# A change to a kernel

A Trainium2 kernel in raw Bass. Each change is traced through the code before it is run; then its result is given, and at the end why.

## The inputs

From the reference program:

~~~python
D_MODEL = 1024
BATCH = 1
SEQ = 256
DEPTH = 2
N_MIXERS = 4
RMS_EPS = 1e-6
HEAD_DIM = 64
N_BUCKETS = 32
MAX_DISTANCE = 1024
N_BIAS_HEADS = D_MODEL // HEAD_DIM
POOL_WINDOWS = (2, 4, 8, 16)
N_POOL_GROUPS = len(POOL_WINDOWS)
POOL_GROUP = D_MODEL // N_POOL_GROUPS
DIL_PAIRS = ((128, 1), (512, 4), (2048, 16))
DIL_HEADS = D_MODEL // HEAD_DIM
DIFF_HEADS = D_MODEL // (2 * HEAD_DIM)
Q_BLOCK = 128
GQA_Q_HEADS = D_MODEL // HEAD_DIM
GQA_KV_HEADS = 4
GQA_WINDOW = 128
D_FF = 7 * D_MODEL // 2
N_EXPERTS = 8
TOP_K = 2
kernel_name = "hybrid_interleaved_encoder"
_drawn_inputs = setup_inputs
def setup_inputs(seed: int = 0) -> dict:
    key = jax.random.key(seed)
    ks = jax.random.split(key, 24)
    f32 = jnp.float32
    def nrm(k, shape, scale):
        return jax.random.normal(k, shape, f32) * scale
    n_a = len(range(0, DEPTH, N_MIXERS))
    n_b = len(range(1, DEPTH, N_MIXERS))
    n_c = len(range(2, DEPTH, N_MIXERS))
    n_d = len(range(3, DEPTH, N_MIXERS))
    n_f = len(range(0, DEPTH, 2))
    n_m = len(range(1, DEPTH, 2))
    D = D_MODEL
    n_dil = len(DIL_PAIRS)
    gqa_cols = (GQA_Q_HEADS + 2 * GQA_KV_HEADS) * HEAD_DIM
    return {
        "x": nrm(ks[0], (BATCH, SEQ, D), 1.0),
        "rel_bias": nrm(ks[1], (N_BUCKETS, N_BIAS_HEADS), 0.5),
        "norm_mix": 1.0 + nrm(ks[2], (DEPTH, D), 0.1),
        "norm_ffn": 1.0 + nrm(ks[3], (DEPTH, D), 0.1),
        "norm_final": 1.0 + nrm(ks[4], (D,), 0.1),
        "a_w_in": nrm(ks[5], (n_a, D, D), D ** -0.5),
        "a_w_group": nrm(ks[6], (n_a, N_POOL_GROUPS, POOL_GROUP, POOL_GROUP), POOL_GROUP ** -0.5),
        "a_scale": 1.0 + nrm(ks[7], (n_a, D), 0.1),
        "a_w_out": nrm(ks[8], (n_a, D, D), D ** -0.5),
        "b_w_in": nrm(ks[9], (n_b, D, n_dil * 3 * DIL_HEADS * HEAD_DIM), D ** -0.5),
        "b_w_out": nrm(ks[10], (n_b, DIL_HEADS * HEAD_DIM, D), (DIL_HEADS * HEAD_DIM) ** -0.5),
        "c_w_in": nrm(ks[11], (n_c, D, 3 * D), D ** -0.5),
        "c_lambda": nrm(ks[12], (n_c, 4, HEAD_DIM), 0.1),
        "c_subln": 1.0 + nrm(ks[13], (n_c, 2 * HEAD_DIM), 0.1),
        "c_w_out": nrm(ks[14], (n_c, D, D), D ** -0.5),
        "d_w_in": nrm(ks[15], (n_d, D, gqa_cols), D ** -0.5),
        "d_sink": nrm(ks[16], (n_d, GQA_Q_HEADS), 1.0),
        "d_w_out": nrm(ks[17], (n_d, GQA_Q_HEADS * HEAD_DIM, D), (GQA_Q_HEADS * HEAD_DIM) ** -0.5),
        "f_w_gate_up": nrm(ks[18], (n_f, D, 2 * D_FF), D ** -0.5),
        "f_w_down": nrm(ks[19], (n_f, D_FF, D), D_FF ** -0.5),
        "m_router": nrm(ks[20], (n_m, D, N_EXPERTS), D ** -0.5),
        "m_w_gate_up": nrm(ks[21], (n_m, N_EXPERTS, D, 2 * D_FF), D ** -0.5),
        "m_w_down": nrm(ks[22], (n_m, N_EXPERTS, D_FF, D), D_FF ** -0.5),
    }
def setup_inputs(seed=0):
    import zlib
    import numpy as np
    out = dict(_drawn_inputs(seed))
    spreads = {}
    factors = {}
    for name, (base, spread) in spreads.items():
        noise = np.random.default_rng([zlib.crc32(name.encode()), seed]).standard_normal(out[name].shape)
        drawn = base * np.exp(spread * noise) if base else spread * noise
        out[name] = __import__('jax').numpy.asarray(drawn.astype(out[name].dtype))
    for name, factor in factors.items():
        out[name] = (out[name] * factor).astype(out[name].dtype)
    return out
~~~

## The kernel

This version passes the check below. Parts that the changes do not touch are left out, as marked.

~~~python
import functools
from contextlib import ExitStack
import concourse.bass as bass
from concourse import mybir
P = 128
RAW = 9
# ... lines 7 to 12 stand in the diff
NT = S // P
KD = D // P
FF = 3584
KF = FF // P
SLABS = FF // 512
HD = 64
HEADS = 16
HH = HEADS // 2
WIDE = S + P
E = 8
CAP = 128
HALF_CAP = 64
LOW = 4
# ... lines 26 to 28 left out
SHIFT = 1000.0
# ... lines 30 to 42 left out
FFN_TILES = DOWN + 2 * DT
T_ATT = T_FFN + FFN_TILES
HALF_TILES = 20
T_MOE = T_ATT + 2 * HALF_TILES
# ... lines 47 to 49 left out
RANK_OF_SLOT = (-1, 0, LOW, 1, LOW + 1, 2, LOW + 2, 3)
def count(i, per, plus=0):
    if isinstance(i, int):
        return i * per + plus
    register, step, first = i
    return register * (step * per) + (first * per + plus)
def one(i):
    return slice(i, i + 1) if isinstance(i, int) else bass.ds(count(i, 1), 1)
def after(i):
    return i + 1 if isinstance(i, int) else (i[0], i[1], i[2] + 1)
def encoder(nc, x_in, rel_bias, gains_t, norm_ffn, norm_final, a_w_in, a_w_group, a_scale, a_w_out,
            b_w_in, b_w_out, f_w_gate_up, f_w_down, m_router, m_w_gate_up, m_w_down,
            c_ident, c_pool, c_bucket, c_band, c_class, c_tri, c_iota, c_tab, c_dump, out):
    with ExitStack() as ctx:
        sem = lambda name: ctx.enter_context(nc.semaphore(name))
# ... lines 65 to 69 left out
        def place(name, shape, dt, parts=P):
            n = 4
            for s in shape:
                n *= s
            t = nc.alloc_sbuf_tensor_at(name, [parts] + list(shape), dt, offset=top[0])
            top[0] += (n + 31) // 32 * 32
            assert top[0] <= limit, (name, top[0] - limit)
            return t
        at_raw = top[0]
        raw = place("raw", [RAW, 2048], F32)
        top[0] = at_raw
        wlo = place("wlo", [RAW, 2048], F32R)
# ... lines 82 to 93 left out
        ident = place("ident", [P], F32)
        band = place("band", [NT, S], F32)
        classes = place("classes", [P], F32)
        tri = place("tri", [2, P], F32)
        iota = place("iota", [2 * P + 16], F32)
        scaleT = place("scaleT", [KD], F32)
        router = place("router", [KD, E], F32)
        routg = place("routg", [KD, E], F32)
        rdiag = place("rdiag", [NT, P], F32)
# ... lines 103 to 108 stand in the diff
        rstd_swapped = place("rstd_swapped", [2], F32)
        rank_item = place("rank_item", [NT, ITEMS], F32)
        gate_item = place("gate_item", [NT, ITEMS], F32)
        ids = place("ids", [16], I32)
        at_hn = top[0]
        hn = place("hn", [NT, D], F32)
# ... lines 115 to 147 left out
        raw_more = place("raw_more", [MORE, 2048], F32)
        top[0] = at_more
        wlo_more = place("wlo_more", [MORE, 2048], F32R)
# ... lines 151 to 197 left out
        raw_full = [sem(f"raw_full{i}") for i in range(RAW + MORE)]
        back_full = sem("back_full")
        over_full = [sem(f"over_full{i}") for i in range(OVER_RAW)]
        hi_done, lo_done, tile_used = sem("hi_done"), sem("lo_done"), sem("tile_used")
# ... lines 202 to 228 left out
        hn_out, e_full, acc_done, x_back = sem("hn_out"), sem("e_full"), sem("acc_done"), sem("x_back")
# ... lines 230 to 233 left out
        y_hi, y_lo, sc_psum, x_added = sem("y_hi"), sem("y_lo"), sem("sc_psum"), sem("x_added")
# ... lines 235 to 237 left out
        gdiag_ready = sem("gdiag_ready")
        right_psum, left_gained = sem("right_psum"), sem("left_gained")
        C_IDENT, C_GAINT, C_BUCKET, C_RELB, C_POOL, C_SCALE, C_BAND, C_CLASS, C_TRI, C_IOTA, C_ROUTER, C_GAIN3, C_GAIN4, C_TAB, C_DUMP = range(15)
        CONST = [
            (ident[:], c_ident), (gainT[:], gains_t), (bucket[:], c_bucket), (relb[:], rel_bias),
# ... lines 243 to 271 left out
        def tile_source(t):
# ... lines 273 to 279 left out
            if t < T_MOE:
# ... lines 281 to 294 left out
        def in_order(t, item):
            return t + item * FFN_TILES
        T_MORE = -(-T_MOE // RAW) * RAW
        def ring(t):
            return t % RAW if t < T_MORE else (t - T_MORE + RAW) % (RAW + MORE)
        fills = [0] * (RAW + MORE)
        filled, before_it = [], []
        owner = [None] * (RAW + MORE)
        for t in range(T_MOE + E * FFN_TILES):
# ... lines 304 to 307 left out
        def slots(t, item=0):
            if isinstance(item, int):
                t = in_order(t, item)
                return ring(t), t % HI
            return (t - T_MOE) % OVER_RAW, (t - T_MOE) % HI
        def full_count(t, item):
            if isinstance(item, int):
                t = in_order(t, item)
                return raw_full[ring(t)], 16 * filled[t]
            t -= T_MOE
            register, step, _ = item
            loads = len(range(t % OVER_RAW, FFN_TILES, OVER_RAW))
            return over_full[t % OVER_RAW], count((register, step, 0), 16 * loads, 16 * (t // OVER_RAW + 1))
        def used_count(t, item, depth):
            if isinstance(item, int):
                return max(in_order(t, item) - depth + 1, 0)
            return count(item, FFN_TILES, max(t - depth + 1, T_MOE))
        def free_count(t, item):
            if isinstance(item, int):
                last = before_it[in_order(t, item)]
                return T_MOE - 1 if last is None else last + 1
            return used_count(t, item, OVER_RAW)
        raw_of = lambda r: raw[:, r] if r < RAW else raw_more[:, r - RAW]
        wlo_of = lambda r: wlo[:, r] if r < RAW else wlo_more[:, r - RAW]
        def make_hi(act, t, item=0):
            r, h = slots(t, item)
            act.wait_ge(*full_count(t, item))
            if t >= HI:
                act.wait_ge(tile_used, used_count(t, item, HI))
            nc.scalar.activation(whi[:, h], raw_of(r), ACT.Copy).then_inc(hi_done, 1)
        def make_lo(dve, t, item=0):
# ... lines 339 to 344 stand in the diff
        def backward(t, first, width):
            return bass.AP(t[:].tensor, first + 511, [[width, P], [-1, 512]])
        def wblk_backward(t, b, item=0):
            r, h = slots(t, item)
            low = backward(wlo, r * 2048 + b * 512, RAW * 2048) if r < RAW else backward(
                wlo_more, (r - RAW) * 2048 + b * 512, MORE * 2048)
            return backward(whi, h * 2048 + b * 512, HI * 2048), low
# ... lines 352 to 355 left out
        def tok(h, l, kb, tb):
            return h[:, kb, tb * P:tb * P + P], l[:, kb, tb * P:tb * P + P]
# ... lines 358 to 363 left out
        def _(sp):
            for a in range(3):
                load_x(sp, a, 0)
            for b in range(4):
                sp.dma_start(raw[:, 0, b * 512:b * 512 + 512],
# ... lines 369 to 371 left out
            def load(t):
                if t >= RAW:
                    sp.wait_ge(tile_used, t - RAW + 1)
                if t == T_GROUP:
                    dst = raw[:, slots(t)[0]].rearrange("p (b n) -> p b n", n=256)
                    src = a_w_group[0].rearrange("g (c p) n -> p (g c) n", p=P)
                else:
                    dst = raw[:, slots(t)[0]].rearrange("p (k n) -> p k n", n=512)
                    src = tile_source(t).rearrange("(k p) n -> p k n", p=P)
                sp.dma_start(dst, src).then_inc(full_count(t, 0)[0], 16)
            def load_expert(t, n, e, by_half=False):
                t_all = T_MOE + t
# ... lines 384 to 388 left out
                dst = raw_of(slots(t_all, n)[0])
                if by_half and t == FFN_TILES - 1:
                    for b in range(4):
                        sp.dma_start(dst[:, b * 512:b * 512 + 512], src[:, b]).then_inc(
                            last_full[b] if b < 3 else full_count(t_all, n)[0], 16)
                    return
                if by_half and t == FFN_TILES - 2:
                    for b in range(2):
                        sp.dma_start(dst[:, b * 1024:b * 1024 + 1024].rearrange("p (k n) -> p k n", n=512),
                                     src[:, 2 * b:2 * b + 2]).then_inc(pre_full if b == 0 else full_count(t_all, n)[0], 16)
# ... lines 399 to 401 left out
                elif t < DOWN or by_half:
                    dst = dst.rearrange("p (k n) -> p k n", n=512)
                sp.dma_start(dst, src).then_inc(full_count(t_all, n)[0], 16)
# ... lines 405 to 413 left out
            for t in range(1, T_MOE):
                load(t)
                for half in range(2):
                    t0 = T_ATT + half * HALF_TILES
                    for late in range(2):
                        if t == t0 + 10 + 6 * late:
                            load_rev(4 * half + 2 * late)
                            load_rev(4 * half + 2 * late + 1)
# ... lines 422 to 426 left out
            for t in range(FFN_TILES, FFN_TILES + CUT):
# ... lines 428 to 430 left out
            for n in range(1, E):
                for t in range(CUT, FFN_TILES):
                    load_expert(t, n, e, n == E - 1)
                if n < E - 1:
                    e = expert(one(n + 2))
                    for t in range(FFN_TILES, FFN_TILES + CUT):
# ... lines 437 to 439 left out
            with sp.Fori(0, OVER) as m:
                with sp.If(m < m_last):
                    sp.wait_ge(hn_out, 32)
                    sp.wait_ge(tile_used, count((m, 1, E), FFN_TILES, T_MOE))
                    sp.dma_start(raw[:, OVER_RAW].rearrange("p (t d) -> p t d", t=NT),
# ... lines 445 to 455 left out
        def _(pool):
# ... lines 457 to 506 left out
            for n in range(E - 1):
# ... lines 508 to 512 left out
                pool.wait_ge(y_hi, 2 * n + 2)
# ... lines 514 to 524 left out
        def _(pe):
            def tile_ready(t, item=0):
                pe.wait_ge(lo_done, count(item, FFN_TILES, t + 1))
            def turn_x(n, kh):
# ... lines 529 to 532 left out
                for b, bank in ((0, G), (1, U)) if kh == 0 else ((2, T), (3, X)):
                    for kk in range(2):
                        for tb in range(NT):
                            mm = pe.transpose(bank[:, kk * S + tb * P:kk * S + tb * P + P],
                                              x[:, tb, (2 * b + kk) * P:(2 * b + kk + 1) * P], ident[:])
                    mm.then_inc(tx_psum, 1)
            def tok_turned(h, l, kb, tb):
                return (h[:, kb, 64:64 + P], l[:, kb, 64:64 + P]) if tb == 0 else (xwh[:, kb], xwl[:, kb])
            def dense(t0, xh, xl, kbs, banks, after=(), amid=None, rows=tok):
                done = 0
                for n, ks in enumerate(kbs):
                    tile_ready(t0 + n)
                    for tb in range(NT):
                        if amid is not None and n == 0 and tb == 1:
                            amid()
                        for b, kb in enumerate(ks):
                            mm = mm3(pe, backward(banks[tb], 0, 512), rows(xh, xl, kb, tb), wblk_backward(t0 + n, b),
# ... lines 550 to 564 left out
            for b in range(4):
                pe.wait_ge(*((first_lo, b + 1) if b < 3 else (lo_done, 1)))
                for tb, bank in enumerate((G, U)):
                    mm = mm3(pe, backward(bank, 0, 512), tok(xTh, xTl, b, tb), wblk_backward(0, b), start=b == 0, stop=False)
# ... lines 569 to 573 left out
            for tb, bank in enumerate((G, U)):
                for b in range(4):
                    mm = mm3(pe, backward(bank, 0, 512), tok(xTh, xTl, 4 + b, tb), wblk_backward(1, b), start=False, stop=b == 3)
# ... lines 577 to 612 left out
            for j in range(SLABS):
# ... lines 614 to 616 left out
                if j == 0:
                    dense(t, xTh, xTl, KH, (G, S0), [lambda: pe.wait_ge(tx_lo, 8)], amid=lambda: turn_x(1, 1))
# ... lines 619 to 652 left out
            for half in range(2):
# ... lines 654 to 674 left out
                def project(n, tb, blocks):
                    tile_ready(t0 + 18 + n)
                    for b in blocks:
                        mm = mm3(pe, backward(((G, U), (Y0, Y1))[n][tb], 0, 512), tok(oTh, oTl, b, tb), wblk_backward(t0 + 18 + n, b),
                                 start=b == 0, stop=b == 3)
                    return mm
                for s in range(9):
                    n = half * 9 + s
                    banks = sets[s % 2]
# ... lines 684 to 691 left out
                    if s % 3 == 2:
                        dense(t0 + 2 * s, xTh, xTl, KH, banks, [lambda: scores(0)] if s == 8 else (),
                              rows=tok_turned if s == 8 else tok)
                        continue
                    for kh in range(2):
                        tile_ready(t0 + 2 * s + kh)
                        for cb in range(4):
# ... lines 699 to 702 left out
                            if n == 0 and kh == 1 and cb == 2:
# ... lines 704 to 707 left out
                                for a in range(2):
                                    mm = pe.matmul(S1[64 * a:64 * a + 64, S:S + 2], ident[:, 64 - 64 * a:P - 64 * a], rstd,
                                                   start=True, stop=True)
                                mm.then_inc(rcols_psum, 1)
                            for b in range(4):
                                kb = 4 * kh + b
                                h_, l_ = wblk(t0 + 2 * s + kh, b)
                                mm = mm3(pe, banks[cb][:, 0:S], (h_[:, cb * P:cb * P + P], l_[:, cb * P:cb * P + P]),
                                         (xTh[:, kb], xTl[:, kb]), start=kb == 0, stop=kb == KD - 1)
# ... lines 717 to 719 left out
                for p in range(HH // 2):
# ... lines 721 to 723 left out
                    for unit in range(4):
# ... lines 725 to 730 left out
                        for c in range(3):
                            mm = pe.transpose(tbanks[n % 3][:, c * P:c * P + P], logit[:, (2 * p + odd) % 4, qt, c * P:c * P + P],
                                              ident[:])
# ... lines 734 to 764 left out
            def route(kbs):
                for kb in kbs:
                    for tb in range(NT):
                        mm = pe.matmul((S0, S1)[tb][:, 0:E], xT[:, kb, tb * P:tb * P + P], routg[:, kb],
                                       start=kb == 0, stop=kb == KD - 1)
# ... lines 770 to 788 left out
            def gather(rows):
                for r, bank in enumerate((G, U, T, X)):
                    for kk in range(2):
                        kb = 2 * r + kk
                        for tb in range(NT):
                            mm = pe.matmul(bank[:, kk * P:kk * P + P], rows[:, tb, kb * P:kb * P + P],
# ... lines 795 to 804 left out
            def turn_tokens(n):
                width = HALF_CAP if n % 2 == 0 else P
                pe.wait_ge(e_full, 16 * n + 16)
                for b, bank in enumerate((G, U)):
                    for kk in range(4):
                        kb = 4 * b + kk
                        mm = pe.transpose(bank[:, kk * P:kk * P + width], e_tok[0:width, kb * P:kb * P + P],
                                          ident[0:width, 0:width])
# ... lines 813 to 817 left out
            def tokens_ready(n, q, direct=None):
# ... lines 819 to 821 left out
                elif q % 2 == 0:
# ... lines 823 to 835 left out
            def turn_sel():
                for tb in range(NT):
                    pe.transpose(Y1[:, tb * P:tb * P + P], sel[:, tb, :].bitcast(F32), ident[:])
# ... lines 839 to 846 left out
            def x_right(tb):
                pe.matmul((G, U)[tb][:], ident[:], x[:, tb, 512:D], start=True, stop=False, skip_group_check=True)
# ... lines 849 to 852 left out
            def full_item(n, k, amid=lambda g: None, late=lambda: None, before_down=lambda: None, direct=None):
                def product(t, xh, xl, banks):
                    tile_ready(T_MOE + t, n)
                    for s, blk, kb, stop in blocks_of(t, False):
                        mm = mm3(pe, backward(banks[s], 0, 512), (xh[:, kb], xl[:, kb]), wblk_backward(T_MOE + t, blk, n),
                                 start=kb == 0, stop=stop)
                    mm.then_inc(tile_used, 1)
                def turn(j):
                    bank = (T, X)[j % 2]
                    pe.wait_ge(h_ready, count(k, SLABS, PAIRS0 + j + 1))
                    if j >= 2:
                        pe.wait_ge(ht_lo, count(k, SLABS, PAIRS0 + j - 1))
                    for c in range(4):
                        mm = pe.transpose(bank[:, c * P:c * P + P], hidden_block(up_rows(j), c), ident[:])
                    mm.then_inc(ht_psum, 1)
                for g in range(PAIRS):
                    if g >= 1:
                        pe.wait_ge(silu_done, count(k, SLABS, PAIRS0 + 2 * g))
                    for q in range(4):
                        if g == 0:
                            tokens_ready(n, q, direct)
                        product(8 * g + q, eTh, eTl, (G, S0))
                        if g >= 1 and q in (1, 2):
                            turn(2 * g - 3 + q)
                    amid(g)
                    for q in range(4):
                        product(8 * g + 4 + q, eTh, eTl, (U, S1))
                pe.wait_ge(silu_done, count(k, SLABS, PAIRS0 + 2 * PAIRS))
                product(SINGLE, eTh, eTl, (G,))
                product(SINGLE + 1, eTh, eTl, (G,))
                turn(2 * PAIRS - 2)
                amid(PAIRS)
                product(SINGLE + 2, eTh, eTl, (U,))
                turn(2 * PAIRS - 1)
                product(SINGLE + 3, eTh, eTl, (U,))
                before_down()
                for qn in range(2 * DT):
                    pe.wait_ge(ht_lo, count(k, SLABS, PAIRS0 + qn // 2 + 1))
                    product(DOWN + qn, hTh, hTl, (Y0, Y1))
                    if qn == 3:
                        turn(SLABS - 1)
                    if qn == 5:
                        late()
            def half_item(n, k, amid=lambda g: None, late=lambda: None, by_half=False, before_down=lambda: None):
                def product(t, xs, banks):
                    if not by_half or t < FFN_TILES - 2:
                        tile_ready(T_MOE + t, n)
                    for s, blk, kb, stop in blocks_of(t, by_half):
                        if by_half and t == FFN_TILES - 2 and blk == 0:
                            pe.wait_ge(pre_lo, 1)
                        if by_half and t == FFN_TILES - 2 and blk == 2:
                            tile_ready(T_MOE + t, n)
                        if by_half and t == FFN_TILES - 1 and blk < 3:
# ... lines 906 to 911 stand in the diff
                    mm.then_inc(tile_used, 1)
                def turn(j):
                    bank = (T, X)[j % 2]
                    pe.wait_ge(gate_copied, count(k, SLABS, j + 1))
                    pe.wait_ge(up_copied, count(k, SLABS, j + 1))
                    if j >= 2:
# ... lines 918 to 923 left out
                for g in range(PAIRS):
# ... lines 925 to 932 left out
                    amid(g)
# ... lines 934 to 939 left out
                amid(PAIRS)
# ... lines 941 to 944 left out
                for t in range(DOWN, FFN_TILES):
# ... lines 946 to 954 left out
                    if t == DOWN + (10 if by_half else 5):
                        late()
            def ahead_of(n):
                def amid(g):
# ... lines 959 to 961 left out
                    if g == PAIRS:
                        pe.wait_ge(pick_ready, n + 2)
                        if n >= 1:
                            pe.wait_ge(y_hi, 2 * n)
                        idx_rows(n + 1)
                return dict(amid=amid, late=lambda: turn_tokens(n), before_down=lambda: pe.wait_ge(from_ready, n + 1))
            full_item(0, 0, direct=0, **ahead_of(0))
            pe.wait_ge(fold_ready, 1)
            for r in range(LOW - 1):
                half_item(2 * r + 1, r, **ahead_of(2 * r + 1))
# ... lines 972 to 977 stand in the diff
                pe.wait_ge(selT_ready, 1)
                pe.wait_ge(y_lo, 1)
                spread_left()
            half_item(E - 1, LOW - 1, last_amid, last_spread, by_half=True)
            pe.wait_ge(y_hi, 2 * E)
            spread_right()
            pe.wait_ge(ids_ready, 2)
            m_last = pe.value_load(ids[0:1, 0:1], min_val=0, max_val=OVER)
            with pe.Fori(0, OVER) as m:
                with pe.If(m < m_last):
# ... lines 988 to 990 left out
                    gather(raw[:, OVER_RAW].rearrange("p (t d) -> p t d", t=NT))
                    full_item((m, 1, E), (m, 1, LOW), functools.partial(last_amid, item=(m, 1, 1)), direct=(m, 1, 1),
                              late=lambda: [x_right(tb) for tb in (1, 0)])
# ... lines 994 to 996 left out
                    pe.wait_ge(y_hi, count((m, 1, 0), 2, 2 * E + 2))
# ... lines 998 to 1001 left out
        def _(act):
# ... lines 1003 to 1005 left out
            def copy(dst, src, s, scale=1.0):
                return nc.scalar.activation(dst, src, ACT.Copy, scale=scale).then_inc(s, 1)
            def root(n):
                nc.scalar.activation(small[:, 9:10], ident[:, 0:1], ACT.Sqrt)
# ... lines 1010 to 1015 left out
            def cut_x(n, kh):
                for b, bank in ((0, G), (1, U)) if kh == 0 else ((2, T), (3, X)):
                    act.wait_ge(tx_psum, 4 * n + b + 1)
                    for kk in range(2):
                        kb = 2 * b + kk
                        last = nc.scalar.activation(xTh[:, kb], bank[:, kk * S:kk * S + S], ACT.Copy,
                                                    scale=gainT[:, n, kb:kb + 1])
                    last.then_inc(tx_hi, 1)
            def ahead(t):
                make_hi(act, t + CUT)
# ... lines 1026 to 1028 left out
            nc.scalar.activation(small[:, 8:9], yTh[:, 0, 0:1].bitcast(F32), ACT.Copy)
# ... lines 1030 to 1033 left out
            for b in range(4):
                act.wait_ge(first_full[b], 16)
                sl = slice(b * 512, b * 512 + 512)
                nc.scalar.activation(whi[:, 0, sl], raw[:, 0, sl], ACT.Copy).then_inc(*((first_hi, 1) if b < 3 else (hi_done, 1)))
# ... lines 1038 to 1057 left out
            for g, bank in enumerate((G, U, Y0, Y1)):
# ... lines 1059 to 1062 left out
                for db in range(2):
                    last = nc.scalar.activation(yTh[:, 2 * g + db, :], bank[:, db * S:db * S + S], ACT.Copy,
# ... lines 1065 to 1102 left out
            for half in range(2):
# ... lines 1104 to 1110 left out
                for s in range(9):
# ... lines 1112 to 1115 left out
                    if s % 3 == 2:
                        act.wait_ge(tile_used, t0 + 2 * s + 2)
                        if s == 2:
                            for tb in range(NT):
                                last = nc.scalar.activation(v[:, tb, 0], sets[s % 2][tb][:], ACT.Copy, scale=rstd[:, tb:tb + 1])
                        else:
                            if s == 8:
                                act.wait_ge(swap_done, 1)
                            for a, rows in enumerate((slice(0, 64), slice(64, P))):
                                to, by = (v[rows, 0, 1 + a], rstd[rows, 0:1]) if s == 5 else (v[rows, a, 2 - a], rstd_swapped[rows, a:a + 1])
                                last = nc.scalar.activation(to, sets[s % 2][0][rows, :], ACT.Copy, scale=by)
# ... lines 1127 to 1152 left out
            nc.scalar.activation(small[:, 9:10], ident[:, 0:1], ACT.Sqrt)
# ... lines 1154 to 1157 left out
            for b, bank in enumerate((G, U, T)):
                act.wait_ge(tx_psum, 12 + b + 1)
                copy(xT[:, 2 * b:2 * b + 2].rearrange("p k s -> p (k s)"), bank[:], xt_act)
                if b == 1:
                    ahead(T_MOE - 1)
# ... lines 1163 to 1176 left out
            nc.scalar.activation(small[:, 10:11], ident[:, 0:1], ACT.Silu)
# ... lines 1178 to 1182 left out
            def cut_next(n, half):
                for b, bank in enumerate((G, U)):
                    act.wait_ge(ga_psum, 2 * n + 1 + b)
                    if half:
                        copy(eTh[:, 4 * b:4 * b + 4, 0:HALF_CAP], bank[:].rearrange("p (k t) -> p k t", k=4)[:, :, 0:HALF_CAP],
                             ga_hi)
                    else:
                        copy(eTh[:, 4 * b:4 * b + 4].rearrange("p k t -> p (k t)"), bank[:], ga_hi)
            def y_scaled(n, summed, h):
                act.wait_ge(tile_used, count(n, FFN_TILES, T_MOE + FFN_TILES))
                act.wait_ge(slot_ready, count(n, 1, 1))
                act.wait_ge(acc_done, summed)
                copy(y_out[:, h * 512:h * 512 + 512], (Y0, Y1)[h][:], y_hi, scale=slot[:, 0:1])
            def y_left(n, tiles=FFN_TILES):
                act.wait_ge(tile_used, count(n, FFN_TILES, T_MOE + tiles))
                copy(yh[:, 0:512], Y0[:], y_hi)
            def y_right(n):
                act.wait_ge(tile_used, count(n, FFN_TILES, T_MOE + FFN_TILES))
                copy(y_out[:, 512:D], Y1[:], y_hi)
            def pre_tile_hi(t, n):
                r, h = slots(t, n)
                act.wait_ge(tile_used, used_count(t, n, HI))
                act.wait_ge(pre_full, 16)
                nc.scalar.activation(whi[:, h, 0:1024], raw_of(r)[:, 0:1024], ACT.Copy).then_inc(pre_hi, 1)
                act.wait_ge(*full_count(t, n))
                nc.scalar.activation(whi[:, h, 1024:2048], raw_of(r)[:, 1024:2048], ACT.Copy).then_inc(hi_done, 1)
            def last_tile_hi(t, n):
                r, h = slots(t, n)
                act.wait_ge(tile_used, used_count(t, n, HI))
                for b in range(4):
                    act.wait_ge(*((last_full[b], 16) if b < 3 else full_count(t, n)))
                    sl = slice(b * 512, b * 512 + 512)
                    nc.scalar.activation(whi[:, h, sl], raw_of(r)[:, sl], ACT.Copy).then_inc(last_hi if b < 3 else hi_done, 1)
            def turned_sel(n):
                act.wait_ge(selT_psum, n)
                nc.scalar.activation(selT[:].rearrange("p t s -> p (t s)"), Y1[:, 0:S], ACT.Copy)
                copy(rcols[:], Y1[:, S:2 * S], selT_ready)
            def full_item(n, k, y_cut, late=lambda: None, alone=False, amid=lambda g: None):
                def ahead(*tiles):
                    for t in tiles:
                        if not alone or t + CUT < FFN_TILES:
                            make_hi(act, T_MOE + t + CUT, n)
                def silu(j):
                    last_tile = 8 * (j // 2) + 4 if j < 2 * PAIRS else SINGLE + 2
                    act.wait_ge(tile_used, count(n, FFN_TILES, T_MOE + last_tile))
                    act.wait_ge(h_ready, count(k, SLABS, PAIRS0 + max(j - 1, 0)))
                    nc.scalar.activation(gate_rows(j), (G, S0)[j % 2][:], ACT.Silu).then_inc(silu_done, 1)
                def hidden_hi(j):
                    act.wait_ge(ht_psum, count(k, SLABS, PAIRS0 + j + 1))
                    copy(hTh[:, 4 * j:4 * j + 4].rearrange("p c t -> p (c t)"), (T, X)[j % 2][:], ht_hi)
                for g in range(PAIRS):
                    t, a, b = 8 * g, 2 * g, 2 * g + 1
                    ahead(t, t + 1, t + 2)
                    if g >= 1:
                        hidden_hi(a - 2)
                    ahead(t + 3)
                    amid(g)
                    silu(a)
                    if g >= 1:
                        hidden_hi(a - 1)
                    ahead(t + 4)
                    silu(b)
                    ahead(t + 5, t + 6, t + 7)
                ahead(SINGLE, SINGLE + 1)
                silu(SLABS - 1)
                hidden_hi(SLABS - 3)
                ahead(SINGLE + 2, SINGLE + 3)
                hidden_hi(SLABS - 2)
                ahead(DOWN, DOWN + 1, DOWN + 2, DOWN + 3, DOWN + 4)
                hidden_hi(SLABS - 1)
                ahead(DOWN + 5, DOWN + 6)
                late()
# ... lines 1255 to 1264 stand in the diff
                        elif not by_half or t + CUT < FFN_TILES:
                            make_hi(act, T_MOE + t + CUT, n)
                def copy_gate(j):
                    last_tile = 8 * (j // 2) + 4 if j < 2 * PAIRS else SINGLE + 2
                    act.wait_ge(tile_used, count(n, FFN_TILES, T_MOE + last_tile))
                    if j >= 2:
                        act.wait_ge(jt_psum, count(k, SLABS, j - 1))
                    copy(gate_rows(j), (G, S0)[j % 2][:], gate_copied)
                def copy_up(j):
                    last_tile = 8 * (j // 2) + 8 if j < 2 * PAIRS else DOWN
                    act.wait_ge(tile_used, count(n, FFN_TILES, T_MOE + last_tile))
                    copy(up_rows(j), (U, S1)[j % 2][:], up_copied)
                def slab_silu(j):
                    act.wait_ge(jt_psum, count(k, SLABS, j + 1))
                    nc.scalar.activation(tsilu[:, j % 2], (T, X)[j % 2][:, 0:256], ACT.Silu).then_inc(jt_silu, 1)
                def slab_hi(j):
                    act.wait_ge(jt_mul, count(k, SLABS, j + 1))
# ... lines 1282 to 1288 stand in the diff
                    if g >= 1:
                        slab_silu(a - 1)
                    amid(g)
                    copy_gate(a)
                    ahead(t + 4)
                    if g >= 1:
                        slab_hi(a - 2)
# ... lines 1296 to 1325 left out
                if by_half:
                    y_cut(0)
                else:
                    late()
                ahead(*range(DOWN + 7, DOWN + 12))
                if by_half:
                    late()
                ahead(DOWN + 12, DOWN + 13)
# ... lines 1334 to 1344 stand in the diff
                if g == 0:
                    turned_sel(1)
            def last_split(h):
# ... lines 1348 to 1354 stand in the diff
                    for t in range(CUT):
                        make_hi(act, T_MOE + t, (m, 1, E))
                    cut_tokens((m, 1, 1))
                    def over_amid(g):
                        if g == 0:
                            turned_sel(count((m, 1, 0), 1, 2))
                    def over_split(h):
# ... lines 1362 to 1364 left out
                    full_item((m, 1, E), (m, 1, LOW), over_split, alone=True, amid=over_amid)
# ... lines 1366 to 1368 left out
            nc.scalar.activation(small[:, 9:10], ident[:, 0:1], ACT.Sqrt)
# ... lines 1370 to 1380 left out
        def _(dve):
# ... lines 1382 to 1397 left out
            def cut_x(n, kh):
                for b, bank in ((0, G), (1, U)) if kh == 0 else ((2, T), (3, X)):
                    dve.wait_ge(tx_hi, 4 * n + b + 1)
                    for kk in range(2):
                        kb = 2 * b + kk
                        last = nc.vector.scalar_tensor_tensor(xTl[:, kb], bank[:, kk * S:kk * S + S], gainT[:, n, kb:kb + 1],
                                                              xTh[:, kb].bitcast(F32), ALU.mult, ALU.subtract)
                    last.then_inc(tx_lo, 1)
            def ahead(t):
                make_lo(dve, t + CUT)
            def add_x(n, banks):
                for tb in range(NT):
                    sl = x[:, tb, n * 512:n * 512 + 512]
                    last = nc.vector.tensor_tensor(sl, banks[tb][:], sl, ALU.add)
# ... lines 1412 to 1416 left out
            for b in range(4):
                dve.wait_ge(*((first_hi, b + 1) if b < 3 else (hi_done, 1)))
                sl = slice(b * 512, b * 512 + 512)
                nc.vector.tensor_tensor(wlo[:, 0, sl], raw[:, 0, sl], whi[:, 0, sl].bitcast(F32),
                                        ALU.subtract).then_inc(*((first_lo, 1) if b < 3 else (lo_done, 1)))
# ... lines 1422 to 1490 left out
            for tb in range(NT):
                last = nc.vector.tensor_scalar(rdiag[:, tb], ident[:], rstd[:, tb:tb + 1], None, ALU.mult)
# ... lines 1493 to 1607 left out
            def pick(table, n, slots):
                for tb in range(NT):
                    last = nc.vector.tensor_scalar(sel[:, tb], slots, table(tb, n), None, ALU.is_equal)
# ... lines 1611 to 1620 left out
            ahead(T_MOE - 1)
            def gates_by_expert():
                nc.vector.tensor_tensor(fold[:], ident[:, 0:HALF_CAP], ident[:, HALF_CAP:P], ALU.add).then_inc(fold_ready, 1)
# ... lines 1624 to 1708 left out
            def cut_next(n, half):
                for b, bank in enumerate((G, U)):
                    dve.wait_ge(ga_hi, 2 * n + 1 + b)
                    ks = slice(4 * b, 4 * b + 4)
                    if half:
                        lo(eTh[:, ks, HALF_CAP:P], bank[:].rearrange("p (k t) -> p k t", k=4)[:, :, 0:HALF_CAP],
                           eTh[:, ks, 0:HALF_CAP], ga_lo)
                    else:
                        f = lambda t: t[:, ks].rearrange("p k t -> p (k t)")
                        lo(f(eTl), bank[:], f(eTh), ga_lo)
            def y_low(n):
                dve.wait_ge(y_hi, count(n, 2, 1))
                lo(yl[:, 0:512], Y0[:], yh[:, 0:512], y_lo)
            def pre_tile_lo(t, n):
                r, h = slots(t, n)
# ... lines 1724 to 1726 left out
                dve.wait_ge(hi_done, t + FFN_TILES * n + 1)
                nc.vector.tensor_tensor(wlo_of(r)[:, 1024:2048], raw_of(r)[:, 1024:2048], whi[:, h, 1024:2048].bitcast(F32),
                                        ALU.subtract).then_inc(lo_done, 1)
            def last_tile_lo(t, n):
                r, h = slots(t, n)
                for b in range(4):
                    dve.wait_ge(*((last_hi, b + 1) if b < 3 else (hi_done, t + FFN_TILES * n + 1)))
                    sl = slice(b * 512, b * 512 + 512)
                    nc.vector.tensor_tensor(wlo_of(r)[:, sl], raw_of(r)[:, sl], whi[:, h, sl].bitcast(F32),
                                            ALU.subtract).then_inc(last_lo if b < 3 else lo_done, 1)
            def gate_diagonal(column):
                for tb in range(NT):
                    last = nc.vector.tensor_scalar(rdiag[:, tb], ident[:], gate_item[:, tb, column], None, ALU.mult)
# ... lines 1740 to 1748 left out
            def routed(n, summed, half):
                def amid(t):
# ... lines 1751 to 1759 left out
                return dict(amid=amid, late=lambda: cut_next(n, half))
            def full_item(n, k, amid=lambda t: None, late=lambda: None, y_cut=lambda: None, alone=False):
                def ahead(*tiles):
                    for t in tiles:
                        if not alone or t + CUT < FFN_TILES:
                            make_lo(dve, T_MOE + t + CUT, n)
                        amid(t)
                def hidden_lo(j):
                    dve.wait_ge(ht_hi, count(k, SLABS, PAIRS0 + j + 1))
                    f = lambda t: t[:, 4 * j:4 * j + 4].rearrange("p c t -> p (c t)")
                    lo(f(hTl), (T, X)[j % 2][:], f(hTh), ht_lo)
                def mul(j):
                    last_tile = 8 * (j // 2) + 8 if j < 2 * PAIRS else DOWN
                    dve.wait_ge(tile_used, count(n, FFN_TILES, T_MOE + last_tile))
                    dve.wait_ge(silu_done, count(k, SLABS, PAIRS0 + j + 1))
                    dve.wait_ge(ht_psum, count(k, SLABS, PAIRS0 + max(j - 1, 0)))
                    nc.vector.tensor_tensor(up_rows(j), (U, S1)[j % 2][:], gate_rows(j), ALU.mult).then_inc(h_ready, 1)
                for g in range(PAIRS):
                    t, a, b = 8 * g, 2 * g, 2 * g + 1
                    ahead(t, t + 1, t + 2)
                    if g >= 1:
                        hidden_lo(a - 2)
                    ahead(t + 3, t + 4)
                    if g >= 1:
                        hidden_lo(a - 1)
                    ahead(t + 5, t + 6)
                    mul(a)
                    ahead(t + 7)
                    mul(b)
                ahead(SINGLE, SINGLE + 1)
                hidden_lo(SLABS - 3)
                ahead(SINGLE + 2, SINGLE + 3)
                hidden_lo(SLABS - 2)
                mul(SLABS - 1)
                ahead(DOWN, DOWN + 1, DOWN + 2, DOWN + 3, DOWN + 4)
                hidden_lo(SLABS - 1)
                ahead(DOWN + 5, DOWN + 6)
                late()
                ahead(*range(DOWN + 7, DOWN + 14))
                y_cut()
# ... lines 1800 to 1806 stand in the diff
                        elif not by_half or t + CUT < FFN_TILES:
                            make_lo(dve, T_MOE + t + CUT, n)
                        amid(t)
                def slab_mul(j):
                    dve.wait_ge(jt_silu, count(k, SLABS, j + 1))
                    if j >= 2:
                        dve.wait_ge(jt_lo, count(k, SLABS, j - 1))
# ... lines 1814 to 1853 left out
                if by_half:
                    y_cut()
                else:
                    late()
                ahead(*range(DOWN + 7, DOWN + 12))
                if by_half:
                    late()
# ... lines 1861 to 1864 left out
            def first_amid(t):
                direct["amid"](t)
                if t in aside:
                    aside[t]()
            full_item(0, 0, first_amid, direct["late"])
            for r in range(LOW - 1):
                half_item(2 * r + 1, r, **routed(2 * r + 1, 48 * r + 64, False))
                full_item(2 * r + 2, r + 1, **routed(2 * r + 2, 48 * r + 96, True))
# ... lines 1873 to 1880 left out
            half_item(E - 1, LOW - 1, last_gates, late=last_add, y_cut=functools.partial(y_low, E - 1), by_half=True)
            with dve.Fori(0, OVER) as m:
                with dve.If(m < m_last):
# ... lines 1884 to 1887 left out
                    for t in range(CUT):
                        make_lo(dve, T_MOE + t, (m, 1, E))
# ... lines 1890 to 1894 left out
                    full_item((m, 1, E), (m, 1, LOW), y_cut=functools.partial(y_low, (m, 1, E)), alone=True)
# ... lines 1896 to 1918 left out
def constants():
# ... lines 1920 to 1938 left out
    slots = np.where(np.arange(P) < CAP, np.arange(P) + SHIFT, -1.0)
    iota = np.concatenate([slots, np.arange(8), np.arange(P) % HALF_CAP + SHIFT, RANK_OF_SLOT]).astype(np.float32)
# ... lines 1941 to 1944 left out
    return {"ident": np.eye(P, dtype=np.float32), "pool": pool, "bucket": bucket, "band": band,
# ... lines 1946 to 1968 left out
~~~

## The check

Each version is built for the chip and then run in the instruction-level simulator with its race detector on. The run must end, and the outputs must be finite and agree with the reference within bounds. A version can fail by a data race, a semaphore race, a deadlock, NaN or inf, wrong values, a read of memory that it has not written, or a refusal by the build. The simulator fills memory that was never written with NaN and refuses most reads of bytes that still belong to an earlier tile.

## Change 1, to the kernel above

~~~diff
--- before.py
+++ after.py
@@ -7,6 +7,7 @@
 HI = 4
 CUT = 3
 OVER_RAW = 7
+WHOLE = 3
 MORE = 2
 D = 1024
 S = 256
@@ -103,6 +104,7 @@
         rcols = place("rcols", [S], F32)
         small = place("small", [16], F32)
         ss, ms, std, rstd = (small[:, 2 * i:2 * i + 2] for i in range(4))
+        marks = place("marks", [2], F32)
         nmin = place("nmin", [4, 2], F32)
         rsum = place("rsum", [4, 2], F32)
         rinv = place("rinv", [4, 2], F32)
@@ -339,6 +341,16 @@
             r, h = slots(t, item)
             dve.wait_ge(hi_done, count(item, FFN_TILES, t + 1))
             nc.vector.tensor_tensor(wlo_of(r), raw_of(r), whi[:, h].bitcast(F32), ALU.subtract).then_inc(lo_done, 1)
+        def whole_hi(act, t, n):
+            act.wait_ge(*full_count(t, n))
+            nc.scalar.activation(marks[:, 0:1], ident[:, 0:1], ACT.Copy).then_inc(hi_done, 1)
+        def whole_lo(dve, t, n):
+            dve.wait_ge(hi_done, count(n, FFN_TILES, t + 1))
+            nc.vector.tensor_copy(marks[:, 1:2], ident[:, 0:1]).then_inc(lo_done, 1)
+        def raw_backward(t, b, n):
+            r = slots(t, n)[0]
+            return backward(raw, r * 2048 + b * 512, RAW * 2048) if r < RAW else backward(
+                raw_more, (r - RAW) * 2048 + b * 512, MORE * 2048)
         def wblk(t, b):
             r, h = slots(t)
             return whi[:, h, b * 512:b * 512 + 512], wlo_of(r)[:, b * 512:b * 512 + 512]
@@ -906,6 +918,10 @@
                             pe.wait_ge(last_lo, blk + 1)
                         if by_half and t == FFN_TILES - 1 and blk == 3:
                             tile_ready(T_MOE + t, n)
+                        if t == WHOLE:
+                            mm = pe.matmul(backward(banks[s], 0, 512), xs[:, kb].bitcast(F32), raw_backward(T_MOE + t, blk, n),
+                                           start=kb == 0, stop=stop)
+                            continue
                         w = wblk_backward(T_MOE + t, blk, n)
                         pe.matmul(backward(banks[s], 0, 512), xs[:, kb], w[0], start=kb == 0, stop=False)
                         mm = pe.matmul(backward(banks[s], 0, 512), xs[:, kb], w[1], start=False, stop=stop)
@@ -972,6 +988,8 @@
                 full_item(2 * r + 2, r + 1, **ahead_of(2 * r + 2))
             def last_amid(g, item=0):
                 if g == 0:
+                    if isinstance(item, int):
+                        pe.wait_ge(y_hi, 2 * (E - 1))
                     pe.wait_ge(gdiag_ready, after(item) if isinstance(item, int) else count(item, 1, 1))
                     turn_sel()
             def last_spread():
@@ -1255,10 +1273,12 @@
                 ahead(*range(DOWN + 7, DOWN + 14))
                 y_cut(0)
                 y_cut(1)
-            def half_item(n, k, y_cut, late=lambda: None, by_half=False, amid=lambda g: None):
+            def half_item(n, k, y_cut, late=lambda: None, by_half=False, amid=lambda g: None, y_before=lambda h: None):
                 def ahead(*tiles):
                     for t in tiles:
-                        if by_half and t + CUT == FFN_TILES - 1:
+                        if t + CUT == WHOLE:
+                            whole_hi(act, T_MOE + t + CUT, n)
+                        elif by_half and t + CUT == FFN_TILES - 1:
                             last_tile_hi(T_MOE + t + CUT, n)
                         elif by_half and t + CUT == FFN_TILES - 2:
                             pre_tile_hi(T_MOE + t + CUT, n)
@@ -1282,7 +1302,11 @@
                     copy(hTh[:, 4 * j:4 * j + 4, 0:HALF_CAP], th[:, j % 2].rearrange("p (c t) -> p c t", c=4), jt_hi)
                 for g in range(PAIRS):
                     t, a, b = 8 * g, 2 * g, 2 * g + 1
-                    ahead(t, t + 1, t + 2)
+                    ahead(t, t + 1)
+                    if g == 0:
+                        y_before(0)
+                        y_before(1)
+                    ahead(t + 2)
                     if g >= 1:
                         slab_silu(a - 2)
                     ahead(t + 3)
@@ -1334,11 +1358,14 @@
                 if not by_half:
                     y_cut(0)
                 y_cut(1)
-            full_item(0, 0, functools.partial(y_scaled, 0, 48), lambda: cut_next(0, True))
+            not_yet = lambda h: None
+            y_before = functools.partial(y_scaled, 0, 48)
+            full_item(0, 0, not_yet, lambda: cut_next(0, True))
             for r in range(LOW - 1):
                 low, high = 2 * r + 1, 2 * r + 2
-                half_item(low, r, functools.partial(y_scaled, low, 48 * r + 64), lambda: cut_next(low, False))
-                full_item(high, r + 1, functools.partial(y_scaled, high, 48 * r + 96), lambda: cut_next(high, True))
+                half_item(low, r, functools.partial(y_scaled, low, 48 * r + 64), lambda: cut_next(low, False), y_before=y_before)
+                y_before = functools.partial(y_scaled, high, 48 * r + 96)
+                full_item(high, r + 1, not_yet, lambda: cut_next(high, True))
             act.wait_ge(ids_ready, 2)
             m_last = act.value_load(ids[0:1, 0:1], min_val=0, max_val=OVER)
             def last_amid(g):
@@ -1348,7 +1375,7 @@
                 if h == 0:
                     act.wait_ge(acc_done, 48 + 48 * LOW - 32)
                     y_left(E - 1, DOWN + DT)
-            half_item(E - 1, LOW - 1, last_split, by_half=True, amid=last_amid)
+            half_item(E - 1, LOW - 1, last_split, by_half=True, amid=last_amid, y_before=y_before)
             with act.Fori(0, OVER) as m:
                 with act.If(m < m_last):
                     y_right((m, 1, E - 1))
@@ -1800,7 +1827,9 @@
             def half_item(n, k, amid=lambda t: None, late=lambda: None, y_cut=lambda: None, by_half=False):
                 def ahead(*tiles):
                     for t in tiles:
-                        if by_half and t + CUT == FFN_TILES - 1:
+                        if t + CUT == WHOLE:
+                            whole_lo(dve, T_MOE + t + CUT, n)
+                        elif by_half and t + CUT == FFN_TILES - 1:
                             last_tile_lo(T_MOE + t + CUT, n)
                         elif by_half and t + CUT == FFN_TILES - 2:
                             pre_tile_lo(T_MOE + t + CUT, n)
~~~

### Trace

**Step 1. The diff in order.**
- `WHOLE = 3`: new constant.
- `marks`: new `[P, 2]` F32 SBUF buffer.
- `whole_hi` / `whole_lo`: token ops on ACT and DVE that step `hi_done` / `lo_done`; `raw_backward` views `raw` / `raw_more`.
- PE `half_item.product`: tile 3 uses one fp32 matmul per block on raw bytes.
- PE `last_amid`: new wait `y_hi >= 14` for the integer item.
- ACT `half_item`: `y_before` parameter, tile 3 through `whole_hi`, and two `y_before` calls between `ahead(1)` and `ahead(2)` at g = 0.
- ACT driver: the full items' `y_scaled` (Y0/Y1 to `y_out`) moves into the next half item.
- DVE `half_item`: tile 3 through `whole_lo`.

**Step 2. Are the raw bytes intact when PE reads them?** `raw` and `wlo` share bytes: `top[0] = at_raw` precedes `wlo`, and the same is done for `wlo_more`. A normal tile is overwritten in place by `make_lo`. For tile 3 neither ACT nor DVE writes it, so the slot keeps the fp32 weights. The order is DMA, then `act.wait_ge(*full_count(t, n))`, `hi_done`, `dve.wait_ge(hi_done, ...)`, `lo_done`, then `tile_ready(T_MOE + t, n)`. `by_half` keeps that wait too, since 3 < FFN_TILES - 2. The chain is complete.

**Step 3. Are the counts right?** For n = 1, the count is FFN_TILES + T_MOE + 4 in `whole_lo` and in `tile_ready`. `t + CUT == WHOLE` holds only at t = 0. The preceding full item makes tiles 0, 1 and 2 ahead and never 3, and a half item's own tail also reaches only the next item's 0 to 2. PE tests the relative t, so it takes the raw path exactly for the tile left uncut. Each tile still gives one `hi_done` and one `lo_done`.

**Step 4. Does skipping the `tile_used` wait free a slot early?** `whole_hi` writes no `whi`. The tile four later in that slot waits for `used_count(..., HI)`, which is tile 3 finished. Tile 4 waits until tile 0 of the item is used. The refill of the raw slot waits through `free_count`, which is `tile_used` past its owner. `mm.then_inc(tile_used, 1)` sits on the last matmul, and the Trainium skill's "TensorE: Matmul & The Clock Gate" says matmuls start and complete in program order. The refill is therefore after the last raw read.

**Step 5. Is the fp32 matmul legal and equal in value?** The stationary operand is `xs[:, kb].bitcast(F32)`, 128 columns: hi in 0:64 and lo in 64:128, as `cut_next(..., half)` writes them. Moving is 512 fp32 values, with the output one 2 KiB bank. Both operands are now F32. hi·whi + hi·wlo becomes hi·W, and likewise for lo, so precision does not fall. Each bank sees kb 0 first in tile 0, so tile 3 has `start=False`, with `stop` from `blocks_of`. Output and weight are both reversed over 512, as before. `raw_backward` uses row widths RAW·2048 and MORE·2048, the same arithmetic as `wblk_backward`. `mm` is assigned before `continue`, so the increment has its instruction.

**Step 6. Marks.** ACT writes `marks[:, 0:1]` and DVE `marks[:, 1:2]`: disjoint bytes, never read. `ident` was read long before by both engines. Repeats are output to the same bytes on one engine, and the waits on `hi_done`, `lo_done` and `tile_used` between two half items bring the earlier one's completion back to that engine. Growth is 32 bytes; the remaining space is not printed.

**Step 7. Deferred copy: can PE overwrite Y0/Y1 first?** In half item n = 1 the products at g = 0 use G, S0, U and S1, and `turn` uses T and X. `idx_rows` follows `pe.wait_ge(y_hi, 2 * n)` = 2, which is both copies of item 0. Down tiles come after that wait in PE order. Middle trip n = 3: `y_hi` 6, covering item 2. Lines 959 to 961 in `amid` are left out and could touch a bank; nothing printed says so.

**Step 8. Last trip, n = 7.** `last_amid(0)` runs `turn_sel`, which writes Y1 while item 6's copy may be pending. The added `pe.wait_ge(y_hi, 2 * (E - 1))` = 14 demands all copies of items 0 to 6. The tuple path of the overflow loop skips it and keeps its own ordering.

**Step 9. Does that wait form a cycle?** ACT reaches `y_before` after tile 4's hi, which needs only tile 0 of the item used. PE uses tile 0 from parts cut during the previous item, and its tokens come from the previous `late()`. `y_scaled(6, 192, h)` needs item 6's tiles, `slot_ready` 7 and `acc_done` 192, which is item 5's sum and precedes it. PE reaches `amid(0)` after tiles 0 to 3, whose tokens precede or do not depend on it. ACT's `turned_sel(1)` comes later, so no circular wait appears.

**Step 10. `y_hi` order.** ACT emits item 0's 1, 2 in item 1, then item 1's 3, 4 at its end, item 2's 5, 6 in item 3, and so on to 14. Then `y_left` gives 15, which matches `y_low`'s count(7, 2, 1) = 15. The Pool's `2 * n + 2` waits see the same sequence.

**Step 11. Is `slot` or `y_out` replaced before the delayed copy?** `y_out` is written only after `acc_done` reaches `summed`: 48, 64, 96, 112, 144, 160, 192, then 208. Each next threshold requires the preceding item's accumulate, hence its `y_hi`. `slot` for item 1 is written in omitted code. `routed(1, 64, ...)` receives the same threshold, which item 0's deferred output must feed, but where it waits (1751 to 1759) is not printed. This stays open.

**Step 12. Could DVE's `acc_done` wait sit too early?** Even at `amid(0)`, ACT needs only PE's tile 0, whose lo exists already. Pool then gets `y_hi` and accumulates. Printed code shows no need for later DVE work. Pool lines 508 to 512 are omitted; the gather for item n + 1's tokens is consumed only at the late part of item n, after the deferred copy.

**Step 13. Weighing.** The riskiest new access is the delayed read of Y1 against `turn_sel`, closed by the new `y_hi` wait of 14. The raw read is closed by the `lo_done` chain and by `tile_used`. Residual risk lies in the hidden writer of `slot` and lines 959 to 961. No printed line leads to a failure, so the forecast is that it passes.

Verdict before the run: it passes the check (chance of passing: 77 in 100).

### Result

The version passed the check. It also gave the right result on a Trainium2 chip.

## Why change 1 passed

A near version failed with a data race:

~~~text
PsumBankConflict: PSUM bank conflict (core 0): PE WRITE(bY1) and the earlier Activation READ(bY1) both use PSUM bank 5, partitions 0-31, and nothing orders them: the earlier instruction is Activation instruction #757 and engine PE is only synchronized with Activation instructions through #754.
Prior Instruction I-13783 : ACT Activation wait:S[acc_done]>=192 out=[dt.float32@y_out_123_set+512:[[1024, 128], [1, 512]]] in=[dt.float32@bY1_set:[[512, 128], [1, 512]], 0, dt.float32@slot_118_set:[[1, 128], [1, 1]], 0] func=ActivationFunctionType.Copy  update:S[y_hi]++1
[cut]
~~~

From that version to this one:

~~~diff
--- before.py
+++ after.py
@@ -989,4 +989,6 @@
             def last_amid(g, item=0):
                 if g == 0:
+                    if isinstance(item, int):
+                        pe.wait_ge(y_hi, 2 * (E - 1))
                     pe.wait_ge(gdiag_ready, after(item) if isinstance(item, int) else count(item, 1, 1))
                     turn_sel()
~~~

The riskiest place is Y1 at the start of the last half item. The change moves item 6's `y_scaled` from the end of its full item to a point after `ahead(t, t + 1)` in item 7. ACT therefore copies Y1 after the tile 3 marker and tile 4's `make_hi`. PE's `last_amid(0)` calls `turn_sel()`, which transposes into Y1. Before that point the printed PE waits, the `y_hi` wait apart, need ACT's work only up to the tile 3 marker (`lo_done` for tile 3, then `gdiag_ready`).

The near version lacks the `y_hi` wait. Its message names ACT #757, reading `bY1` with `wait:S[acc_done]>=192`, which is item 6's right half. PE was ordered only through #754. The gap of three fits tile 4's `make_hi`, the Y0 copy and the Y1 copy. The PE instruction is not named; likely it is a transpose in `turn_sel`.

`pe.wait_ge(y_hi, 2 * (E - 1))` asks for 14, the second copy of item 6, so the read finishes first. Items 1 to 6 have `pe.wait_ge(y_hi, 2 * n)` before later work. In the kernel before the change the copies preceded the ACT op for tile 3, so PE's tile 3 wait covered them.

The deciding rule, in the message and "PSUM — Partial Sum Buffer", is that two engines on one bank and quadrant must be ordered.

The trace in hindsight. The forecast was right. Step 8 decided it: it found `turn_sel` writing Y1 against item 6's delayed copy, and 14 recounts as 2 · 7. Step 5's "Each bank sees kb 0 first in tile 0" rested on the omitted `blocks_of`. Step 9's place for `amid(0)`, after tiles 0 to 3, rested on omitted half-item lines. Step 11's open doubt over who rewrites `slot`, and the doubt over the omitted lines 959 to 961 in step 7, are settled for these runs by the simulator pass and the correct chip result.

To carry over. To find such a fault when a PSUM evacuation is moved later on its engine, find every next writer of that bank, including one-off transposes in the last item, and check that its wait covers the evacuation in its new place, for example by naming the evacuation's own semaphore count; an older wait on a tile counter may have covered it only through queue position.
